# A change to a kernel

A Trainium2 kernel in raw Bass. Each change is traced through the code before it is run; then its result is given, and at the end why.

## The inputs

From the reference program:

~~~python
D_MODEL = 2048
BATCH = 1
SEQ = 256
DEPTH = 1
CHUNK = 64
N_META = 16
HEAD_DIM = 128
SB_HEADS = 8
FOX_HEADS = 8
SB_WIDTH = SB_HEADS * HEAD_DIM
FOX_WIDTH = FOX_HEADS * HEAD_DIM
MIX_WIDTH = SB_WIDTH + FOX_WIDTH
C_IN = 3 * SB_WIDTH + 4 * FOX_WIDTH + FOX_HEADS
Q_BLOCK = 128
PEER_HEADS = 8
PEER_TOPK = 16
N_KEYS = 128
N_EXPERTS = N_KEYS * N_KEYS
D_KEY = 256
PEER_BLOCK = 128
EPS = 1e-6
N_ATTN_HEADS = 8
ATTN_WIDTH = N_ATTN_HEADS * HEAD_DIM
MOBA_BLOCK = 256
MOBA_TOPK = 3
Q_CHUNK = 32
ROPE_THETA = 10000.0
SSM_WIDTH = D_MODEL // 2
SSM_GROUP = 16
SSM_GROUPS = SSM_WIDTH // SSM_GROUP
SSM_STATE = 64
FFN_HIDDEN = 5632
CONV_WIDTH = 3
N_BRANCHES = 2
N_MOD = 6
IN_WIDTH = 3 * ATTN_WIDTH + SSM_WIDTH + N_BRANCHES * D_MODEL
NEG_INF = -1e30
_drawn_inputs = setup_inputs
def setup_inputs(seed=0):
    out = dict(first_inputs(seed))
    for name, value in second_inputs(seed + 1).items():
        if name != "x":
            out[name + "_2"] = value
    return out
def setup_inputs(seed=0):
    import zlib
    import numpy as np
    out = dict(_drawn_inputs(seed))
    spreads = {}
    factors = {'fox_q_gain': 4.75,
     'fox_k_gain': 5.353,
     'sb_out_gain': 2.991,
     'fox_out_gain': 4.491,
     'norm_ffn': 2.714,
     'b_mod_2': 7.94,
     'norm1_g_2': 8.0,
     'q_norm_g_2': 8.0,
     'k_norm_g_2': 8.0,
     'ssm_lambda_re_2': 64.0,
     'ssm_lambda_im_2': 64.0,
     'ssm_log_dt_2': 64.0,
     'ssm_b_re_2': 64.0,
     'ssm_b_im_2': 64.0,
     'ssm_c_re_2': 64.0,
     'ssm_c_im_2': 64.0,
     'w_glu_2': 3.336,
     'b_glu_2': 196.793,
     'norm2_g_2': 8.0,
     'conv_b_2': 33.473}
    for name, (base, spread) in spreads.items():
        noise = np.random.default_rng([zlib.crc32(name.encode()), seed]).standard_normal(out[name].shape)
        drawn = base * np.exp(spread * noise) if base else spread * noise
        out[name] = __import__('jax').numpy.asarray(drawn.astype(out[name].dtype))
    for name, factor in factors.items():
        out[name] = (out[name] * factor).astype(out[name].dtype)
    return out
~~~

## The kernel

This version passes the check below. Parts that the changes do not touch are left out, as marked.

~~~python
from contextlib import ExitStack, contextmanager
import numpy as np
import concourse.bass as bass
from concourse import mybir
F32 = mybir.dt.float32
F32R = mybir.dt.float32r
I32 = mybir.dt.int32
U32 = mybir.dt.uint32
ALU = mybir.AluOpType
ACT = mybir.ActivationFunctionType
AX = mybir.AxisListType
P = 128
# ... lines 13 to 26 left out
N_SUB = 128
# ... lines 28 to 44 left out
STREAM = [("w_in", 112), ("w_out", 32), ("w_query", 32), ("peer_u", 256), ("peer_v", 256), ("w_in_2", 128),
          ("w_glu", 8), ("w_attn_br", 16), ("w_ssm_br", 16), ("w_out_2", 32), ("w_up", 176), ("w_down", 88)]
FIRST = {}
_n = 0
for _name, _halves in STREAM:
    FIRST[_name] = _n
# ... lines 51 to 53 left out
class Steps:
    def __init__(self, eng, sem):
        self.eng, self.sem, self.done, self.turn = eng, sem, 0, 0
    def link(self, ins):
        ins.then_inc(self.sem, 1)
        self.done += 1
        self.eng.wait_ge(self.sem, self.turn + self.done)
    @contextmanager
    def loop(self, turns, links, first=0):
        with self.eng.Fori(first, turns) as i:
            self.done -= first * links
            before, self.turn = self.done, i * links
            yield i
            assert self.done - before == links, (self.done - before, links)
            self.turn = 0
            self.done = before + links * turns
def quarter(q):
    return slice(q * HALF // 2, (q + 1) * HALF // 2)
def build(nc, d, out):
    ctx = ExitStack()
    with ctx:
# ... lines 75 to 149 left out
        ga = region(0, N_SUB, SEQ)
        TAIL = 88
        qx = region(TAIL * SEQ, 16, SEQ)
        sx = region((TAIL + 16) * SEQ, 2, 16, N_SUB)
# ... lines 154 to 204 left out
        x1_saved, x1_back, x0_again = sem("x1_saved"), sem("x1_back"), sem("x0_again")
# ... lines 206 to 234 left out
        sb_z, sb_soft, sb_vt, sb_v, sb_log, sb_after, sb_logw, sb_expw, sb_out, sb_free, sb_squared, sb_added, sb_summed = (
            sem("sb_" + n) for n in "z soft vt v log after logw expw out free squared added summed".split())
# ... lines 237 to 239 left out
        ma_staged, ma_scores, ma_v, ma_max, ma_exp, ma_p, ma_pt, ma_ptc, ma_out = (
            sem("ma_" + n) for n in "staged scores v max exp p pt ptc out".split())
# ... lines 242 to 246 left out
        row_ready, best_ready, best_exp, picks_done, picks_turned, picks_ready = (
            sem("pk_" + n) for n in "row best exp done turned ready".split())
        cols_hot, rows_hot, gates_done, gates_used, gelu_used = (
            sem("g_" + n) for n in "cols rows done used gelu".split())
# ... lines 251 to 253 left out
        ang_ready, sin_ready, rot_sq, swapped, rot_done = (sem("r_" + n) for n in "ang sin sq swapped done".split())
# ... lines 255 to 271 left out
        def _(sp):
# ... lines 273 to 276 left out
            for name, halves in STREAM:
                with sp.Fori(0, halves // RING) as g:
# ... lines 279 to 286 left out
        def _(pool):
# ... lines 288 to 307 left out
            with pool.Fori(0, MOD_EARLY) as part:
# ... lines 309 to 337 left out
            with pool.Fori(MOD_FIRST, N_MOD) as part:
# ... lines 339 to 342 left out
            pool.wait_ge(stage_lo, N_SUB)
# ... lines 344 to 350 left out
        def _(pe):
# ... lines 352 to 355 left out
            def dense(name, chunk0, width, turns=None, inputs=None):
                first, n = turns or (0, dict(STREAM)[name] // 8)
                if inputs is not None:
                    dense_turn(name, chunk0, width, first, inputs=inputs)
                    first += 1
                with pe.Fori(first, n) as g:
# ... lines 362 to 381 left out
            def dense_turn(name, chunk0, width, g, after=None, inputs=None, halves=None, shift=0):
                h0_ = FIRST[name]
                o = KEYS - width
                if True:
                    for c in range(4):
                        pe.wait_ge(banks_free, g * 4 + (chunk0 + c + 1))
                        for half in range(2):
                            for kc in range(8):
                                if kc % 4 == 0:
                                    pe.wait_ge(lo_ready, g * 16 + 2 * (RING + h0_ + 2 * c + half) + kc // 4 + 1)
                                    if inputs is not None and c == 0:
                                        pe.wait_ge(in_ready, inputs + 2 * half + kc // 4 + 1)
                                at_ = slice(kc * P, (kc + 1) * P)
                                hi, lo = (hhi[:, half * 8:, o:], hlo[:, half * 8:, o:]) if halves is None else halves[half]
                                last = three(PS[:, (c + shift) % 4, 0:width], whi[:, half, at_], wlo[:, half, at_], hi[:, kc, :], lo[:, kc, :],
                                             half == 0 and kc == 0, half == 1 and kc == 7)
                                if kc % 4 == 3:
                                    last.then_inc(quarters_used, 1)
                        if after is not None:
                            after(c)
            def dense_step(name, chunk0, c, inputs=None, width=SEQ):
# ... lines 403 to 405 left out
                for half in range(2):
                    for kc in range(8):
                        if kc % 4 == 0:
                            pe.wait_ge(lo_ready, 2 * (RING + h0_ + 2 * c + half) + kc // 4 + 1)
                            if inputs is not None:
                                pe.wait_ge(in_ready, inputs + 2 * half + kc // 4 + 1)
                        at_ = slice(kc * P, (kc + 1) * P)
                        last = three(PS[:, c % 2, 0:width], whi[:, half, at_], wlo[:, half, at_],
                                     hhi[:, half * 8 + kc, o:], hlo[:, half * 8 + kc, o:],
                                     half == 0 and kc == 0, half == 1 and kc == 7)
                        if kc % 4 == 3:
                            last.then_inc(quarters_used, 1)
            def dense_half(name, chunk0, base, hi=hhi[:, :, META:], lo=hlo[:, :, META:]):
                h0_ = FIRST[name]
                with pe.Fori(0, dict(STREAM)[name] // 8) as g:
                    for c in range(8):
                        pe.wait_ge(banks_free, g * 8 + (chunk0 + c + 1))
                        for kc in range(8):
                            if kc % 4 == 0:
                                pe.wait_ge(lo_ready, g * 16 + 2 * (RING + h0_ + c) + kc // 4 + 1)
                            at_ = slice(kc * P, (kc + 1) * P)
                            last = three(PS[:, (c + 2) % 4, 0:SEQ], whi[:, c % 2, at_], wlo[:, c % 2, at_],
                                         hi[:, base + kc, :], lo[:, base + kc, :], kc == 0, kc == 7)
                            if kc % 4 == 3:
                                last.then_inc(quarters_used, 1)
            def spread(name, turns, first, staged):
                h0_ = FIRST[name]
                def body(g, opening):
                    for b in range(4):
                        pe.wait_ge(stage_lo, g * 4 + (staged + b + 1))
                        for half in range(2):
                            if opening and b == 0 and half == 1:
                                pe.wait_ge(banks_free, 4 + 336 + 2 * FC)
                            for m in range(8):
                                if m % 4 == 0:
                                    pe.wait_ge(lo_ready, g * 16 + 2 * (RING + h0_ + 2 * b + half) + m // 4 + 1)
                                mm = half * 8 + m
                                at_ = slice(m * P, (m + 1) * P)
                                last = three(PS[:, (mm // 2 + 4) % 8, (mm % 2) * SEQ:(mm % 2 + 1) * SEQ], whi[:, half, at_],
                                             wlo[:, half, at_], hhi[:, b % 2, META:], hlo[:, b % 2, META:],
                                             opening and b == 0 and mm % 2 == 0, False, skip_group_check=True)
                                if m % 4 == 3:
                                    last.then_inc(quarters_used, 1)
                if first:
# ... lines 450 to 458 stand in the diff
                        for half in range(2):
                            for q in range(2):
                                pe.wait_ge(lo_ready, g * 16 + 2 * (RING + h0_ + 2 * b + half) + q + 1)
                                for t in range(2):
                                    o_ = slice(META + t * P, META + (t + 1) * P)
                                    bank = PS[:, t * 4 + half * 2 + q, :]
                                    pe.matmul(bank, hhi[:, b % 2, o_], whi[:, half, quarter(q)], start=opens, stop=False, skip_group_check=True)
                                    pe.matmul(bank, hhi[:, b % 2, o_], wlo[:, half, quarter(q)], start=False, stop=False, skip_group_check=True)
# ... lines 467 to 475 stand in the diff
                                     start=True, stop=True)
                last.then_inc(mod_summed, 1)
            pe.wait_ge(consts_ready, 2)
            for g in range(4):
                pe.wait_ge(squares, g + 1)
                for q in range(4):
                    last = pe.matmul(PS[32 * q:32 * q + 32, 7, 0:KEYS], ones[:, 0:32], sq0[:, 4 * g + q, :], start=g == 0, stop=g == 3)
            last.then_inc(sums_by_four, 1)
            pe.wait_ge(sums_kept, 1)
            pe.matmul(PS[:, 6, 0:KEYS], ones[:, :], rstd[:, 1, :], start=True, stop=True).then_inc(sums, 1)
            def fox_scores(h):
                pe.wait_ge(qk_ready, 2 * h + 2)
                pe.wait_ge(fa_ptc, 2 * h)
                for t in range(2):
                    n = META + P if t == 0 else KEYS
                    z = PS[:, 2, 0:n] if t == 0 else PS[:, 2, META + P:META + P + n]
                    pe.matmul(z, fox_q[:, h, META + t * P:META + (t + 1) * P], fox_k[:, h, 0:n], start=True, stop=False)
                    last = pe.matmul(z, ident[0:HEADS, h:h + 1].to_broadcast([HEADS, P]), negf[:, 0:n], start=False, stop=True)
                last.then_inc(fa_scores, 1)
            def fox_values_turned(h):
                pe.wait_ge(banks_free, 4 + 16 + h + 1)
                for k in range(2):
                    pe.transpose(PS[:, 3, k * P:(k + 1) * P], fox_v[:, h, META + k * P:META + (k + 1) * P], ident[:, :])
                pe.transpose(PS[0:META, 3, 2 * P:3 * P], fox_v[:, h, 0:META], ident[:, :]).then_inc(fa_vt, 1)
            def fox_weights_turned(h):
                pe.wait_ge(fa_p, h + 1)
                pe.wait_ge(fa_v, 2 * h + 2)
                second = META + P
                for k, at_ in enumerate((META, second + META, second + META + P)):
                    pe.transpose(PS[:, 2, k * P:(k + 1) * P], fox_P[:, at_:at_ + P], ident[:, :])
                for t, at_ in enumerate((0, second)):
                    last = pe.transpose(PS[0:META, 3, t * P:(t + 1) * P], fox_P[:, at_:at_ + META], ident[:, :])
                last.then_inc(fa_pt, 1)
# ... lines 509 to 599 left out
            for n in range(KC):
                pe.wait_ge(banks_free, 56 + n + 1)
                for half in range(2):
                    hi, lo = (fox_hi, fox_lo) if half == 0 else (hhi[:, 0:8, META:], hlo[:, 0:8, META:])
                    for kc in range(8):
                        if kc % 4 == 0:
                            pe.wait_ge(lo_ready, 2 * (RING + FIRST["w_out"] + 2 * n + half) + kc // 4 + 1)
                            if n == 0:
                                pe.wait_ge(in_ready, SPLITS["h"] + 2 * half + kc // 4 + 1)
                        at_ = slice(kc * P, (kc + 1) * P)
                        last = three(PS[:, (n + 2) % 4, 0:SEQ], whi[:, half, at_], wlo[:, half, at_], hi[:, kc, :], lo[:, kc, :],
                                     half == 0 and kc == 0, half == 1 and kc == 7)
# ... lines 612 to 614 left out
            sum_squares(sq0[:, :, META:], squares_mid, added_mid)
            dense("w_query", 72, SEQ, inputs=SPLITS["merged"])
            pe.wait_ge(banks_free, 4 + 88)
            pe.wait_ge(keys_in, 16)
            for n in range(8):
                t, q4 = n // 4, n % 4
                for k in range(4):
                    hp = q4 * 4 + k
                    last = pe.matmul(PS[:, n, k * P:(k + 1) * P], qx[:, hp, t * P:(t + 1) * P],
                                     keysx[:, hp * P:(hp + 1) * P], start=True, stop=True)
                last.then_inc(sx_done, 1)
            pe.wait_ge(sx_copied, 8)
            pe.wait_ge(modw_used, MOD_FIRST * KC + MOD_RING)
            dense_turn("peer_u", 88, SEQ, 0, lambda k: sum_mod(modmid, 4 * k, 4 * k + 4, 0, 7))
            dense("peer_u", 88, SEQ, (1, GATED // 4))
            pe.wait_ge(picks_done, 48)
            for n in range(6):
                pe.transpose(PS[:, 4 + n // 4, (n % 4) * P:(n % 4 + 1) * P], sel[:, n % 3, n // 3, :],
                             ident[:, :]).then_inc(picks_turned, 1)
            def gate_sums(bank, rows, cols):
                for k in range(4):
                    last = pe.matmul(PS[:, bank, k * P:(k + 1) * P], rows[:, k, :], cols[:, k, :], start=True, stop=True)
                last.then_inc(gates_done, 1)
            with pe.Fori(GATED // 4, N_SUB // 4) as g:
                def gates_beside(k):
                    pe.wait_ge(rows_hot, g * 4 + (k + 1 - GATED))
                    pe.wait_ge(cols_hot, g * 4 + (k + 1 - GATED))
                    pe.wait_ge(gates_used, g * 4 + (k + 1 - GATED))
                    gate_sums(4 + k, rows_one, cols_one)
                dense_turn("peer_u", 88, SEQ, g, gates_beside)
            for k in range(4):
                pe.wait_ge(rows_hot, BESIDE + min(k + 1, 2))
                pe.wait_ge(cols_hot, BESIDE + k + 1)
# ... lines 648 to 655 stand in the diff
                    for t in range(2):
# ... lines 657 to 662 stand in the diff
            last.then_inc(sums, 1)
            pe.wait_ge(modw_used, N_MOD * KC + MOD_RING)
            for n in range(5):
                sum_mod(modlate.rearrange("p a b -> p (a b)"), 8 * n, 8 * n + 8, 0, 7)
            def project(n):
                pe.wait_ge(bc_in[n % 2], 16 * (n // 2) + 16)
                pe.wait_ge(banks_free, 4 + 216 + n + 1)
                pe.wait_ge(bc_used, n)
                for q in range(4):
                    for part in range(2):
                        last = pe.matmul(PS[:, 2 + q, part * SEQ:(part + 1) * SEQ], bst[32 * q:32 * q + 32, n % 2, part, :],
                                         p2[32 * q:32 * q + 32, 24 + n, :], start=True, stop=True)
                last.then_inc(s5_bu, 1)
            def read_out(n):
                p, q_, ta, tb = s5_set[n % 2]
                pe.wait_ge(s5_x, n + 1)
                pe.wait_ge(s5_ys, n)
                for k, (part, of) in enumerate(((0, ta), (2, tb), (1, q_), (1, p))):
                    for q in range(4):
                        last = pe.matmul(PS[32 * q:32 * q + 32, 6, 0:SEQ], cc[:, part, 4 * n + q, :], of[:, q, :],
                                         start=k == 0, stop=k == 3)
                last.then_inc(s5_y, 1)
            def spread_two(r):
                if r == 0:
                    pe.wait_ge(head_rstd, 2)
                else:
                    pe.wait_ge(qk_ready, 16 + r)
                for k in range(2):
                    n = QK_ROUNDS[r] + k
                    last = pe.matmul(PS[:, 7, k * SEQ:(k + 1) * SEQ], spread_of(n),
                                     rstd[:, 0, 0:SEQ], start=True, stop=True)
                last.then_inc(head_wide, 1)
            def swap_two(r):
# ... lines 696 to 756 left out
            for c in range(64):
                dense_step("w_in_2", 216, c, SPLITS["h2"] if c == 0 else None)
# ... lines 759 to 768 left out
            def early_chunk(g, c):
                pe.wait_ge(banks_free, 336 + 4 * g + c + (3 if g == 0 and c < 2 else 1))
                for kc in range(KC):
                    half = kc // 8
                    if kc % 4 == 0:
                        pe.wait_ge(lo_ready, 2 * (RING + FIRST["w_up"] + 8 * g + 2 * c + half) + kc // 4 % 2 + 1)
# ... lines 775 to 777 left out
                    last = three(PS[:, c, 0:SEQ + 2], whi[:, half, at_], wlo[:, half, at_], early[:, 0, kc, 0:SEQ + 2],
# ... lines 779 to 788 left out
            spread("w_down", FC // 4, True, N_SUB)
        @block.scalar
        def _(sc):
# ... lines 792 to 800 left out
            def copy_out(name, chunk0, tiles, at, dst, func, width):
                with sc.Fori(0, tiles // 4) as g:
# ... lines 803 to 806 left out
            def copy_squares(name, dst, squares_to, width, turns=(0, 4)):
                with sc.Fori(*turns) as g:
# ... lines 809 to 816 left out
            def split_only(name, tiles):
                with sc.Fori(0, tiles // 4) as g:
                    for k in range(4):
                        split(g, FIRST[name], 2 * k + 2)
            def split_input(n, src, base, group, o, shift=None):
                for k in range(src.shape[1] // group):
                    sc.wait_ge(in_f32, n + k + 1)
                    if shift is not None:
# ... lines 825 to 830 left out
            def spread_in(name, turns, of, staged, last, lead=0, of_lead=None, beside=None):
                def body(g, end, of, to=None):
                    for k in range(4):
                        if not (end and k == 3):
                            sc.wait_ge(quarters_used, g * 16 + 2 * (PAIRS + FIRST[name] + 2 * k))
                            f(hhi[:, (k + 1) % 2, META:], to if to is not None and k == 3 else of(g * 4 + (k + 1)),
                              ACT.Copy).then_inc(stage_hi, 1)
                        if not (end and last and k == 3):
                            split(g, FIRST[name], 2 * k + 2)
                if lead:
                    f(hhi[:, 0, META:], of_lead(0), ACT.Copy).then_inc(stage_hi, 1)
                    with sc.Fori(0, lead - 1) as g:
                        body(g, False, of_lead)
                    body(lead - 1, False, of_lead, of(4 * lead))
                    sc.wait_ge(stage_lo, 4 * lead)
                    sc.dma_start(x2[:, :, :], d["x1"]).then_inc(x1_back, 16)
                if beside is not None:
                    for g in range(lead, 9):
                        body(g, False, of)
                        beside(g)
                    lead = 9
                with sc.Fori(lead, turns - 1) as g:
                    body(g, False, of)
                body(turns - 1, True, of)
# ... lines 855 to 868 left out
            def split_quarter(m, q):
                if q == 0:
                    sc.wait_ge(raw_in[m % RING], 16 * (m // RING + 1))
                sc.wait_ge(quarters_used, 2 * m + q + 1)
                f(whi[:, m % PAIRS, quarter(q)], raw[:, m % RING, quarter(q)], ACT.Copy).then_inc(hi_ready, 1)
            def split_half(m):
                for q in range(2):
                    split_quarter(m, q)
# ... lines 877 to 964 left out
            with sc.Fori(0, 4) as g:
# ... lines 966 to 980 left out
            def gelus(g, start, k):
                split(g, FIRST["peer_u"] + 2 * start, 2 * k + 2)
                sc.wait_ge(quarters_used, g * 16 + 2 * (PAIRS + FIRST["peer_u"] + 2 * (start + k + 1)))
                f(ga[:, g * 4 + (start + k), :], PS[:, k, 0:SEQ], ACT.Gelu).then_inc(banks_free, 1)
            def gelu_out(start, turns):
                with sc.Fori(0, turns) as g:
# ... lines 987 to 1000 left out
            with sc.Fori(0, 15) as u:
# ... lines 1002 to 1005 left out
            for c in range(GATED, N_SUB):
                b = c - GATED
                if b > 0:
                    sc.wait_ge(gates_done, b)
                for k in range(4):
                    i = f(rows_one[:, k, :], ramp[:, 0:P], ACT.Abs, scale=-1.0, bias=picked[:, 0, 4 * b + k:4 * b + k + 1])
                s.link(i)
                f(rows_one, rows_one, ACT.Relu, scale=-1.0, bias=1.0).then_inc(rows_hot, 1)
                split(0, FIRST["peer_u"], 2 * c + 2)
                sc.wait_ge(quarters_used, 2 * (PAIRS + FIRST["peer_u"] + 2 * (c + 1)))
                if b > 0:
                    if b > 1:
                        sc.wait_ge(gelu_used, b - 1)
                    f(scrap[:, 0:4 * b], PS[:, c % 4, 0:4 * b], ACT.Gelu)
                f(ga[:, c, 4 * b:], PS[:, c % 4, 4 * b:SEQ], ACT.Gelu).then_inc(banks_free, 1)
            sc.wait_ge(quarters_used, 2 * (PAIRS + FIRST["peer_v"]))
            for k in range(2):
                for t in range(4):
                    token = 4 * (BESIDE + k) + t
                    i = f(rows_end[:, k, t, :], ramp[:, 0:P], ACT.Abs, scale=-1.0, bias=picked[:, 0, token:token + 1])
                s.link(i)
                f(rows_end[:, k, :, :], rows_end[:, k, :, :], ACT.Relu, scale=-1.0, bias=1.0).then_inc(rows_hot, 1)
            sc.wait_ge(gates_used, 4 + SEQ // 4)
            def state_steps(g):
                if g == 4:
                    sc.wait_ge(x1_saved, 16)
                    sc.dma_start(convw, d["convw"]).then_inc(lam_in, 16)
                    sc.dma_start(posi, d["pos"]).then_inc(lam_in, 16)
                    sc.dma_start(lamp[:, 0:3, :], d["lam"]).then_inc(lam_in, 16)
                if g == 5:
                    sc.wait_ge(lam_in, 48)
                    f(lamp[:, 2, :], lamp[:, 2, :], ACT.Exp).then_inc(lam_a, 1)
                elif g == 7:
                    sc.wait_ge(lam_b, 1)
                    f(lamp[:, 3, :], lamp[:, 3, :], ACT.Exp).then_inc(lam_c, 1)
                    f(lam_sin, lamp[:, 4, :], ACT.Sin).then_inc(lam_c, 1)
# ... lines 1042 to 1053 stand in the diff
                if n >= 2 and at == 0:
                    sc.wait_ge(s5_x, n - 1)
                if at < 2:
                    for q in (2 * at, 2 * at + 1):
                        i = f(s5_sin[n % 2][:, q, :], ramp[:, :], ACT.Copy, scale=lamp[:, 2, 4 * n + q:4 * n + q + 1])
                    if at == 1:
                        s.link(i)
                elif at == 2:
                    f(s5_cos[n % 2], s5_sin[n % 2], ACT.Copy, bias=ROUND).then_inc(s5_raw, 1)
            def sines(n, part, at):
                cos, sin = s5_cos[n % 2], s5_sin[n % 2]
                if part == 0 and at == 0:
                    sc.wait_ge(s5_angr, n + 1)
                    f(cos, sin, ACT.Sin, scale=PI_BELOW)
                elif part == 0 and at == 1:
                    s.link(f(sin, sin, ACT.Sin, scale=-2 * PI_BELOW))
                elif part == 1 and at == 0:
                    s.link(f(cos, cos, ACT.Square))
                elif part == 1 and at == 1:
                    f(cos, cos, ACT.Copy, scale=-2.0, bias=1.0).then_inc(s5_sinr, 1)
            def between(c, at):
                n, k = divmod(c, 5)
                if k == 1 and n < 8:
                    turns(n, at)
                if k in (3, 4) and n < 8:
                    sines(n, k - 3, at)
            def beside_in_2(c):
                if c == 1:
                    sc.wait_ge(in_ready, SPLITS["h3"])
                    sc.wait_ge(ang_ready, 1)
                    f(sinr, angr, ACT.Sin)
                    s.link(f(cosr, angr, ACT.Sin, scale=0.5))
                    f(cosr, cosr, ACT.Square).then_inc(sin_ready, 1)
                if c == 49:
# ... lines 1088 to 1108 left out
            for c in range(64):
                beside_in_2(c)
                for at in range(4):
                    split_quarter(FIRST["w_in_2"] + 2 * c + 2 + at // 2, at % 2)
# ... lines 1113 to 1115 left out
                sc.wait_ge(quarters_used, 2 * (PAIRS + FIRST["w_in_2"] + 2 * (c + 1)))
# ... lines 1117 to 1179 left out
            for c in range(EARLY + 4):
                split_quarter(FIRST["w_up"] + 2 * c + 2, 0)
                split_quarter(FIRST["w_up"] + 2 * c + 2, 1)
                if c % 2 == 1 and c >= 3:
                    silu(c - 2)
                split_quarter(FIRST["w_up"] + 2 * c + 3, 0)
# ... lines 1186 to 1193 left out
                split_quarter(FIRST["w_up"] + 2 * c + 3, 1)
# ... lines 1195 to 1212 left out
            with sc.Fori(EARLY // 4 + 1, 21) as g:
# ... lines 1214 to 1216 left out
            spread_in("w_down", FC // 4, lambda j: act[:, j, :], N_SUB, True)
        @block.vector
        def _(dv):
# ... lines 1220 to 1232 left out
            def split_only(name, tiles):
                with dv.Fori(0, tiles // 4) as g:
# ... lines 1235 to 1242 left out
            def spread_in(name, turns, of, staged, last, lead=0, of_lead=None, beside=None):
                def body(g, end, of, to=None, beside=None):
                    for k in range(4):
                        if not (end and k == 3):
                            dv.wait_ge(stage_hi, g * 4 + (staged + k + 2))
                            dv.tensor_tensor(hlo[:, (k + 1) % 2, META:],
                                             to if to is not None and k == 3 else of(g * 4 + (k + 1)), hhi[:, (k + 1) % 2, META:],
                                             ALU.subtract).then_inc(stage_lo, 1)
                        if not (end and last and k == 3):
                            split(g, FIRST[name], 2 * k + 2)
                        if beside is not None:
                            beside(g, k)
                if lead:
                    dv.wait_ge(stage_hi, staged + 1)
                    dv.tensor_tensor(hlo[:, 0, META:], of_lead(0), hhi[:, 0, META:], ALU.subtract).then_inc(stage_lo, 1)
                    with dv.Fori(0, lead - 1) as g:
                        body(g, False, of_lead)
                    body(lead - 1, False, of_lead, of(4 * lead))
                if beside is not None:
                    for g in range(lead, turns - 1):
                        body(g, False, of, None, beside)
                else:
                    with dv.Fori(lead, turns - 1) as g:
                        body(g, False, of)
                body(turns - 1, True, of)
            def normalise(turn, width, x, h, group0, gain, shift=None, bank=7):
# ... lines 1269 to 1280 left out
                def low(k):
                    dv.wait_ge(in_hi, group0 + k + 1)
                    if shift is None:
# ... lines 1284 to 1338 left out
            def split_quarter(m, q):
                dv.wait_ge(hi_ready, 2 * m + q + 1)
                dv.tensor_tensor(wlo[:, m % PAIRS, quarter(q)], raw[:, m % RING, quarter(q)],
                                 whi[:, m % PAIRS, quarter(q)], ALU.subtract).then_inc(lo_ready, 1)
            def split_half(m):
                for q in range(2):
                    split_quarter(m, q)
# ... lines 1346 to 1458 left out
            with dv.Fori(0, 4) as g:
# ... lines 1460 to 1477 left out
            with s.loop(16, 27) as u:
                low(u, 0)
                dv.wait_ge(row_ready, u + 1)
                for side, v in ((0, v1), (1, v2)):
                    a = st[:, side * N_SUB:(side + 1) * N_SUB]
                    b = st2[:, side * N_SUB:(side + 1) * N_SUB]
# ... lines 1484 to 1533 left out
            with dv.Fori(16, GATED // 4) as g:
# ... lines 1535 to 1550 left out
            def apply_gates(b, made):
                dv.wait_ge(gates_done, b + 1)
                of = PS[:, 4 + b % 4, :].rearrange("p (t j) -> p j t", t=4)
                i = dv.tensor_tensor(ga[:, 0:made, 4 * b:4 * b + 4], ga[:, 0:made, 4 * b:4 * b + 4], of[:, 0:made, :], ALU.mult)
                if made < N_SUB:
                    i = dv.tensor_copy(ga[:, made:, 4 * b:4 * b + 4], of[:, made:, :])
                i.then_inc(gates_used, 1)
            def gate_late(c):
                n = 4 * (c - GATED)
                dv.wait_ge(gates_used, 4 + c - GATED)
                dv.tensor_tensor(ga[:, c, 0:n], ga[:, c, 0:n], scrap[:, 0:n], ALU.mult).then_inc(gelu_used, 1)
            for c in range(GATED, N_SUB):
# ... lines 1563 to 1572 left out
            dv.wait_ge(quarters_used, 2 * (PAIRS + FIRST["peer_v"]))
# ... lines 1574 to 1581 left out
            gate_late(N_SUB - 1)
            apply_gates(BESIDE - 1, N_SUB)
            dv.wait_ge(gelu_used, BESIDE - 1)
            for k in range(4):
                apply_gates(BESIDE + k, N_SUB)
# ... lines 1587 to 1592 left out
            def beside_values(g, k):
                if g == 6 and k == 3:
                    dv.wait_ge(lam_a, 1)
                    link(dv.tensor_tensor(mag, lr, dt, ALU.mult))
                    link(dv.tensor_tensor(phi, li, dt, ALU.mult))
                    link(dv.tensor_scalar(t[0], phi, INV_2PI, None, ALU.mult))
                    reduce_angle(phi, t[0]).then_inc(lam_b, 1)
                if g == 8 and k == 3:
                    dv.wait_ge(lam_c, 3)
                    link(dv.tensor_tensor(t[0], sh, sh, ALU.mult))
                    link(dv.tensor_tensor(t[0], t[0], mag, ALU.mult))
                    link(dv.tensor_scalar(t[1], mag, -1.0, None, ALU.add))
                    link(dv.scalar_tensor_tensor(t[0], t[0], -2.0, t[1], ALU.mult, ALU.add))
                    link(dv.tensor_tensor(t[1], mag, sn, ALU.mult))
                    link(dv.tensor_tensor(t[2], lr, lr, ALU.mult))
                    link(dv.tensor_tensor(t[3], li, li, ALU.mult))
                    link(dv.tensor_tensor(t[2], t[2], t[3], ALU.add))
                    link(dv.reciprocal(t[3], t[2]))
                    link(dv.tensor_tensor(cre, t[0], lr, ALU.mult))
                    link(dv.tensor_tensor(t[2], t[1], li, ALU.mult))
                    link(dv.tensor_tensor(cre, cre, t[2], ALU.add))
                    link(dv.tensor_tensor(cre, cre, t[3], ALU.mult))
                    link(dv.tensor_tensor(cim, t[1], lr, ALU.mult))
                    link(dv.tensor_tensor(t[2], t[0], li, ALU.mult))
                    link(dv.tensor_tensor(cim, cim, t[2], ALU.subtract))
                    link(dv.tensor_tensor(cim, cim, t[3], ALU.mult))
                    link(dv.tensor_scalar(dt, phi, INV_2PI, None, ALU.mult))
                    dv.memset(small[:, 26:27], 0.0).then_inc(s5_lam, 1)
                if 14 <= g < 30 and k < 3:
                    part, kc = divmod(3 * (g - 14) + k, KC)
                    acc, row = modlate[:, part, :], modring_late[:, kc % MOD_RING, :]
                    part += MOD_FIRST
                    dv.wait_ge(modw_in[kc % MOD_RING], part * (KC // MOD_RING * 16) + (kc // MOD_RING + 1) * 16)
                    dv.wait_ge(modw_used, part * KC + kc + MOD_RING)
                    if kc == 0:
                        i = dv.tensor_scalar(acc, row, small[:, 8:9], None, ALU.mult)
                    else:
# ... lines 1630 to 1645 stand in the diff
            def coefficients(c):
                if c == 1:
                    dv.wait_ge(c_in, 16)
                    dv.tensor_tensor(cc[:, 0, :, :], cr, across(cre), ALU.mult)
                    dv.tensor_tensor(cc[:, 1, :, :], cr, across(cim), ALU.mult)
                    dv.tensor_tensor(ct[:, 0, :, :], ci, across(cim), ALU.mult)
                elif c == 2:
                    link(dv.tensor_tensor(ct[:, 1, :, :], ci, across(cre), ALU.mult))
                elif c == 3:
                    dv.tensor_tensor(cc[:, 2, :, :], ct[:, 0, :, :], cc[:, 0, :, :], ALU.subtract)
                    dv.tensor_tensor(cc[:, 0, :, :], cc[:, 0, :, :], ct[:, 0, :, :], ALU.subtract)
                else:
                    link(dv.scalar_tensor_tensor(cc[:, 1, :, :], cc[:, 1, :, :], -1.0, ct[:, 1, :, :], ALU.mult, ALU.subtract))
            def turns_left(n):
                sin, cos = s5_sin[n % 2], s5_cos[n % 2]
                dv.wait_ge(s5_raw, n + 1)
                dv.scalar_tensor_tensor(sin, cos, -ROUND, sin, ALU.add, ALU.subtract).then_inc(s5_angr, 1)
            bre, bim = PS[:, 2:6, 0:SEQ], PS[:, 2:6, SEQ:]
            def scan_step(n, k, at):
                cos, sin = s5_cos[n % 2], s5_sin[n % 2]
                p, q_, ta, tb = s5_set[n % 2]
                decay = lambda q: mag[:, 4 * n + q:4 * n + q + 1].to_broadcast([P, SEQ])
                if k == 0 and at == 0:
                    if n >= 2:
                        dv.wait_ge(s5_y, n - 1)
                    dv.wait_ge(s5_sinr, n + 1)
                    dv.wait_ge(s5_bu, n + 1)
                    dv.tensor_tensor(p, cos, bre, ALU.mult)
                elif k == 0 and at == 1:
                    dv.tensor_tensor(ta, sin, bim, ALU.mult)
                elif k == 0 and at == 2:
                    link(dv.tensor_tensor(q_, cos, bim, ALU.mult))
                elif k == 1 and at == 0:
                    dv.tensor_tensor(tb, sin, bre, ALU.mult).then_inc(bc_used, 1)
# ... lines 1680 to 1785 left out
            for c in range(64):
                beside_in_2(c)
                for at in range(4):
                    split_quarter(FIRST["w_in_2"] + 2 * c + 2 + at // 2, at % 2)
# ... lines 1790 to 1818 left out
            for k in range(16):
                split_quarter(FIRST["w_ssm_br"] + k + 2, 0)
                if k < 15:
                    split_quarter(FIRST["w_ssm_br"] + k + 2, 1)
# ... lines 1823 to 1834 left out
            split_quarter(FIRST["w_ssm_br"] + 17, 1)
# ... lines 1836 to 1877 left out
            for c in range(EARLY + 4):
                split_quarter(FIRST["w_up"] + 2 * c + 2, 0)
                split_quarter(FIRST["w_up"] + 2 * c + 2, 1)
# ... lines 1881 to 1890 left out
                split_quarter(FIRST["w_up"] + 2 * c + 3, 0)
                if 5 <= c < 5 + KC:
                    low_part(c - 5)
                split_quarter(FIRST["w_up"] + 2 * c + 3, 1)
# ... lines 1895 to 1901 left out
            def up_turn(g, end=False):
                for k in range(4):
                    if end and k == 3:
                        dv.wait_ge(stage_hi, N_SUB + 1)
# ... lines 1906 to 1920 left out
            spread_in("w_down", FC // 4, lambda j: act[:, j, :], N_SUB, True)
# ... lines 1922 to 1928 left out
def kernel(x, meta_tokens, norm_mix, w_in, b_forget, fox_q_gain, fox_k_gain, sb_out_gain, fox_out_gain, w_out,
           norm_ffn, peer_w_query, peer_sub_keys, peer_u, peer_v, c_2, positions_2, w_mod_2, b_mod_2, norm1_g_2,
           w_in_2, q_norm_g_2, k_norm_g_2, ssm_lambda_re_2, ssm_lambda_im_2, ssm_log_dt_2, ssm_b_re_2, ssm_b_im_2,
# ... lines 1932 to 1945 left out
    half = P // 2
    freq = (np.float32(10000.0) ** (-np.arange(half, dtype=np.float32) / np.float32(half))).astype(np.float32)
# ... lines 1948 to 1961 left out
    a["keys"] = np.asarray(peer_sub_keys)[0].reshape(16 * N_SUB, P).T
    a["peer_u"] = np.asarray(peer_u)[0]
    a["peer_u"] = a["peer_u"].reshape(N_SUB, N_SUB, 2, 8, P).transpose(1, 2, 4, 3, 0).reshape(-1, P, HALF)
    a["peer_v"] = np.asarray(peer_v)[0].reshape(N_SUB, N_SUB, D).transpose(1, 0, 2)
    a["peer_v"] = rows_of(np.roll(a["peer_v"], 16, axis=0))
    a["w_mod"] = np.asarray(w_mod_2)[0].reshape(KC, P, N_MOD, D).transpose(2, 0, 1, 3).reshape(N_MOD * KC, P, D)
    order = list(range(24, 32)) + list(range(24)) + list(range(32, 64))
    a["w_in_2"] = chunks(np.asarray(w_in_2)[0].reshape(D, 64, P)[:, order].reshape(D, 64 * P))
# ... lines 1970 to 1978 left out
    lam.append(np.repeat(np.asarray(ssm_log_dt_2)[0].reshape(32, 2), half, axis=1).T)
    a["lam"] = np.stack(lam, axis=1)
    s5_b = np.zeros((8, 4, 2, 16, 2, 2, half), np.float32)
    s5_c = np.zeros((8, 2, half, 2, 4, 2, 16), np.float32)
    for part, (b, c) in enumerate(((ssm_b_re_2, ssm_c_re_2), (ssm_b_im_2, ssm_c_im_2))):
        b = np.asarray(b)[0].reshape(8, 4, 2, half, 16)
        c = np.asarray(c)[0].reshape(8, 4, 2, 16, half)
# ... lines 1986 to 2001 left out
~~~

## The check

Each version is built for the chip and then run in the instruction-level simulator with its race detector on. The run must end, and the outputs must be finite and agree with the reference within bounds. A version can fail by a data race, a semaphore race, a deadlock, NaN or inf, wrong values, a read of memory that it has not written, or a refusal by the build. The simulator fills memory that was never written with NaN and refuses most reads of bytes that still belong to an earlier tile.

## Change 1, to the kernel above

~~~diff
--- before.py
+++ after.py
@@ -450,9 +450,9 @@
                     body(0, True)
                 with pe.Fori(1 if first else 0, turns) as g:
                     body(g, False)
-            def spread_tokens(name, turns, staged):
+            def spread_tokens(name, turns, staged, closing):
                 h0_ = FIRST[name]
-                def body(g, opening):
+                def body(g, opening, after=None):
                     for b in range(4):
                         opens = opening and b == 0
                         pe.wait_ge(stage_lo, g * 4 + (staged + b + 1))
@@ -467,9 +467,12 @@
                                     last = pe.matmul(bank, hlo[:, b % 2, o_], whi[:, half, quarter(q)], start=False,
                                                      stop=False, skip_group_check=True)
                                 last.then_inc(quarters_used, 1)
+                                if after is not None and b == 3:
+                                    after(2 * half + q)
                 body(0, True)
-                with pe.Fori(1, turns) as g:
+                with pe.Fori(1, turns - 1) as g:
                     body(g, False)
+                body(turns - 1, False, closing)
             def sum_mod(acc, n0, n1, at, bank=6):
                 for n in range(n0, n1):
                     last = pe.matmul(PS[:, bank, at + n:at + n + 1], acc[:, n * P:(n + 1) * P], ones[:, 0:1],
@@ -648,8 +651,7 @@
                 pe.wait_ge(gates_used, BESIDE + k + 1)
                 gate_sums(4 + k, rows_end[:, k, :, :], cols_end[:, k, :, :])
             pe.wait_ge(gates_used, 4 + SEQ // 4)
-            spread_tokens("peer_v", N_SUB // 4, 0)
-            for q in range(4):
+            def turn_sums(q):
                 pe.wait_ge(acc_copied_a, q + 1)
                 pe.wait_ge(acc_copied_v, q + 1)
                 for c in range(4 * q, 4 * q + 4):
@@ -657,6 +659,12 @@
                         last = pe.transpose(PS[:, (c // 2 % 2) * 4 + q, (c % 2) * SEQ + t * P:(c % 2) * SEQ + (t + 1) * P],
                                             acc_t[:, t, c * P:(c + 1) * P], ident[:, :])
                 last.then_inc(acc_turned, 1)
+            def turn_sums_behind(done):
+                if done > 0:
+                    turn_sums(done - 1)
+                if done == 3:
+                    turn_sums(3)
+            spread_tokens("peer_v", N_SUB // 4, 0, turn_sums_behind)
             for c in range(KC):
                 pe.wait_ge(squares_pv, c // 4 + 1)
                 last = pe.matmul(PS[:, 0, 0:SEQ], ones[:, :], sqb[:, c, :], start=c == 0, stop=c == KC - 1)
@@ -1042,12 +1050,20 @@
                     f(lam_sinh, lamp[:, 4, :], ACT.Sin, scale=0.5).then_inc(lam_c, 1)
             spread_in("peer_v", N_SUB // 4, lambda j: ga[:, j - 16, :], 0, False, 4, lambda j: ga[:, j + 112, :], state_steps)
             sc.wait_ge(modw_used, N_MOD * KC + MOD_RING)
-            for q in range(4):
+            def sums_out(q):
                 sc.wait_ge(quarters_used, 2 * (PAIRS + FIRST["w_in_2"]) - 3 + q)
                 f(acc_t[:, 0, q * 512:(q + 1) * 512], PS[:, q, :], ACT.Copy).then_inc(acc_copied_a, 1)
-            for q in range(4):
+            def square_four(q):
                 sc.wait_ge(x2_ready, q + 1)
                 f(sqb[:, 4 * q:4 * q + 4, :], x2[:, 4 * q:4 * q + 4, :], ACT.Square).then_inc(squares_pv, 1)
+            sums_out(0)
+            sums_out(1)
+            sums_out(2)
+            square_four(0)
+            sums_out(3)
+            square_four(1)
+            square_four(2)
+            square_four(3)
             root(3)
             split_input(SPLITS["h2"], h2b, 0, 4, META, lambda c: mod[:, c:c + 1])
             def turns(n, at):
@@ -1630,16 +1646,24 @@
                         i = dv.scalar_tensor_tensor(acc, row, small[:, 8 + kc:9 + kc], acc, ALU.mult, ALU.add)
                     i.then_inc(modw_used, 1)
             spread_in("peer_v", N_SUB // 4, lambda j: ga[:, j - 16, :], 0, False, 4, lambda j: ga[:, j + 112, :], beside_values)
-            for q in range(4):
+            def sums_out(q):
                 dv.wait_ge(quarters_used, 2 * (PAIRS + FIRST["w_in_2"]) - 3 + q)
                 move(acc_t[:, 1, q * 512:(q + 1) * 512], PS[:, 4 + q, :]).then_inc(acc_copied_v, 1)
-            dv.wait_ge(x1_back, 16)
-            for q in range(4):
+            def add_four(q):
                 dv.wait_ge(acc_turned, q + 1)
                 for a in range(2):
                     part = x2[:, 4 * q + 2 * a:4 * q + 2 * a + 2, :]
                     i = dv.tensor_tensor(part, part, PS[:, 4 * a + q, :].rearrange("p (b t) -> p b t", b=2), ALU.add)
                 i.then_inc(x2_ready, 1)
+            sums_out(0)
+            sums_out(1)
+            dv.wait_ge(x1_back, 16)
+            add_four(0)
+            sums_out(2)
+            add_four(1)
+            sums_out(3)
+            add_four(2)
+            add_four(3)
             normalise(3, SEQ, x2, h2b, SPLITS["h2"], lambda c: gmod[:, c:c + 1], lambda c: mod[:, c:c + 1], 0)
             across = lambda v: v.unsqueeze(2).to_broadcast([P, 32, 32])
             cr, ci = cst[:, 0, :, :], cst[:, 1, :, :]
~~~

### Trace

1. The diff, hunk by hunk.
- Hunk 1, PE: `spread_tokens` gains `closing`, and `body` gains `after`.
- Hunk 2, PE: `after(2 * half + q)` follows `last.then_inc(quarters_used, 1)` when `b == 3`. The `Fori` ends at `turns - 1` and the last turn is unrolled.
- Hunks 3 and 4, PE: the transpose loop becomes `turn_sums(q)`, called inside the last turn. It touches `acc_copied_a`, `acc_copied_v`, `acc_turned`, `acc_t` and banks q and 4+q.
- Hunk 5, ScalarE: bank copies into `acc_t[:, 0]` and squares of `x2` into `sqb` are interleaved.
- Hunk 6, VectorE: bank copies into `acc_t[:, 1]` and adds into `x2` are interleaved, and the `x1_back` wait moves.

2. Counts. `turns` = 128/4 = 32. The turns are g=0 (opening), g=1..30 in the `Fori`, and g=31 unrolled, so there are still 32 of them. Each turn gives 16 increments. Let B = 2·(PAIRS + FIRST["w_in_2"]). `peer_v` directly precedes `w_in_2` in `STREAM`. The wait before `peer_v`, `2 * (PAIRS + FIRST["peer_v"])`, has the same form, and 32·16 = 512 = 2·256 closes the gap, so B is the count at the end of `peer_v`. In g=31, b=3, the quarters j = 2·half+q = 0..3 bring the count to B−3, B−2, B−1, B. This matches `- 3 + q` in both `sums_out`. Quarter j writes banks `t * 4 + j`, that is j and 4+j, for the last time.

3. New PE order: M0, M1, T0, M2, T1, M3, T2, T3. M_j waits on `lo_ready`, and M0 also on `stage_lo` ≥ 128. T_q waits for both copy semaphores ≥ q+1.

4. Does a transpose clear the written-bits of a bank that is still accumulating? The Trainium skill, PSUM page, states that a `first_mm` write clears bits only in the 2 KiB bank that holds its output. T0 covers c=0..3: `(c // 2 % 2) * 4 + 0` gives banks 0, 0, 4, 4, at columns 0..511. T1 uses banks 1 and 5, T2 uses 2 and 6, T3 uses 3 and 7. T0 comes after M1, while M2 and M3 write banks 2, 6, 3 and 7. T1 comes after M2, and only M3 is left, on banks 3 and 7. No open group shares a bank with a transpose.

5. Can PE stall on a copy that sits behind work which needs a later M? On ScalarE and VectorE, `sums_out` follows the whole of `spread_in("peer_v", ..., False, ...)`. With `last` False, the final body still runs `split(g, FIRST[name], 2 * k + 2)` at k=3. That splits stream halves FIRST+256 and FIRST+257, the first two of `w_in_2`. The bodies of both `split` functions are left out. The printed `split_quarter` shows the rule: `sc.wait_ge(quarters_used, 2 * m + q + 1)` before it overwrites `whi[:, m % PAIRS, quarter(q)]`.

6. Running that rule. The waits of the form `2 * (PAIRS + FIRST[...])` put the initial credit at 2·PAIRS. PE indexes `whi[:, half]` with half 0 and 1, and the split runs two halves ahead, which gives PAIRS = 2. With F = FIRST["w_in_2"], B = 2F+4.
- m=F, q=0: 2F+1 = B−3, which needs M0.
- m=F, q=1: B−2, which needs M1.
- m=F+1, q=0: 2F+3 = B−1, which needs M2.
- m=F+1, q=1: B, which needs M3.

7. Does the finding hold without the unseen body? Three printed facts fix it.
- The ScalarE loop over `w_in_2` starts at `FIRST["w_in_2"] + 2 * c + 2`, so halves F and F+1 are split earlier. The `last=False` tail of `spread_in` is that place, while `w_down` passes True because nothing follows it.
- Half F+1 overwrites `whi[:, 1, :]`. M2 reads `whi[:, 1, quarter(0)]` and M3 reads `whi[:, 1, quarter(1)]`.
- Any ordered split of F+1 must therefore follow the completion of M2 and M3, and `quarters_used` signals those.

8. The cycle. The Trainium skill, PSUM page, states that the ScalarE and VectorE queues are strict FIFO. ScalarE reaches `sums_out(0)` only after the split of half F+1, which waits for `quarters_used` ≥ B−1 and then ≥ B. PE issues M0 and M1, which bring the count to B−2. It then enters `turn_sums(0)` through `after(1)` and blocks at `pe.wait_ge(acc_copied_a, 1)`. That increment comes only from ScalarE's `sums_out(0)`. M2 is behind this wait in the PE stream, so the count stays at B−2. ScalarE waits for B−1 and PE waits for ScalarE. Before the change all four M ran ahead of the first `acc_copied_a` wait, so the split always got its count.

9. VectorE is held too. Its final `split` waits on `hi_ready` for half F+1 (`2 * m + q + 1` in the printed `split_quarter`), which ScalarE never raises. `acc_copied_v` therefore stays at 0 as well, a second blocked edge into T0.

10. Is a race met before the stall? Up to M1 the instruction streams of all three engines match the earlier order, with the same waits, apart from the unrolling of g=31. That unrolling turns register expressions into the constants g·16 = 496 and g·4 = 124. No copy, transpose, add or square of the new order executes before the stall.

11. The remaining interleave, taken on its own.
- VectorE's `add_four(0)` waits for `acc_turned` ≥ 1 (T0), which needs `sums_out(0)` on both engines, already issued.
- `sums_out(2)` needs M2, which follows T0, and `add_four(1)` needs T1, which needs only copies 0 and 1.
- ScalarE's `square_four(0)` needs `x2_ready` ≥ 1 from `add_four(0)`, which does not depend on ScalarE's `sums_out(3)`.
- T3 needs that copy, which comes after `square_four(0)`, so this chain has no cycle.
- Bank reads are ordered: `add_four(q)` reads banks q and 4+q behind `acc_turned`, and T_q sits behind both copies.
- The placement of `acc_t` and `sqb` is left out, so an overlap between them cannot be tested.

12. Legality. The operands, engines and shapes of the moved instructions are unchanged. The unrolled turn adds about 100 matmuls and no memory, so a refusal by the build is not expected.

13. Weighing. The cycle of step 8 does not depend on timing: PE stops at `acc_copied_a` ≥ 1 with `quarters_used` at B−2, while ScalarE's prefetch split of half F+1 needs B−1 before it can reach the copy. It is met on every schedule and precedes every reordered access, so it ranks above any possible overlap of `sqb` and `acc_t`. The forecast is a deadlock in the last turn of `peer_v`.

Verdict before the run: it deadlocks (chance of passing: 4 in 100).

### Result

The version deadlocked.

~~~text
DeadlockException: Deadlock detected!
simulate(): machine quiescent with 11 timeline(s) still parked — deadlock:
  Core 0: ACT waits for PE, PE waits for ACT.
  The program has branches, so an instruction said to be still to come may never run.
  Core 0: ACT is stuck at I-18441 (Activation, kernel.py:808): quarters_used (Sem106) is 1378 and must be >= 1379. PE I-7224 (Matmult, kernel.py:467) would add 1, but comes 14 instructions after I-7209, where PE is stuck; 529 more instructions would add to it.
  Core 0: PE is stuck at I-7209 (EventSemaphore, just before kernel.py:659): acc_copied_a (Sem250) is 0 and must be >= 1. ACT I-18446 (Activation, kernel.py:1055) would add 1, but comes 3 instructions after I-18441, where ACT is stuck; 3 more instructions would add to it.
  Core 0: PL is stuck at I-1098 (DMACopy, kernel.py:348): s5_bcused (Sem226) is 0 and must be >= 1. DVE I-25120 (TensorTensor, kernel.py:1703) would add 1, but comes 100 instructions after I-24966, where DVE is stuck; 7 more ins
~~~

## Trying a fix

Step 8 found this cycle, with step 9 holding VectorE. `quarters_used` 1378 is B-2; ACT's 1379 is B-1, for half F+1, quarter 0. PE lacks `acc_copied_a` 1. Both engines must copy each finished bank before splitting the `w_in_2` quarter whose count lies behind a transpose.

~~~diff
--- before.py
+++ after.py
@@ -1049,5 +1049,5 @@
                     f(lam_sin, lamp[:, 4, :], ACT.Sin).then_inc(lam_c, 1)
                     f(lam_sinh, lamp[:, 4, :], ACT.Sin, scale=0.5).then_inc(lam_c, 1)
-            spread_in("peer_v", N_SUB // 4, lambda j: ga[:, j - 16, :], 0, False, 4, lambda j: ga[:, j + 112, :], state_steps)
+            spread_in("peer_v", N_SUB // 4, lambda j: ga[:, j - 16, :], 0, True, 4, lambda j: ga[:, j + 112, :], state_steps)
             sc.wait_ge(modw_used, N_MOD * KC + MOD_RING)
             def sums_out(q):
@@ -1058,8 +1058,12 @@
                 f(sqb[:, 4 * q:4 * q + 4, :], x2[:, 4 * q:4 * q + 4, :], ACT.Square).then_inc(squares_pv, 1)
             sums_out(0)
+            split_quarter(FIRST["w_in_2"], 0)
             sums_out(1)
+            split_quarter(FIRST["w_in_2"], 1)
             sums_out(2)
+            split_quarter(FIRST["w_in_2"] + 1, 0)
             square_four(0)
             sums_out(3)
+            split_quarter(FIRST["w_in_2"] + 1, 1)
             square_four(1)
             square_four(2)
@@ -1646,5 +1650,5 @@
                         i = dv.scalar_tensor_tensor(acc, row, small[:, 8 + kc:9 + kc], acc, ALU.mult, ALU.add)
                     i.then_inc(modw_used, 1)
-            spread_in("peer_v", N_SUB // 4, lambda j: ga[:, j - 16, :], 0, False, 4, lambda j: ga[:, j + 112, :], beside_values)
+            spread_in("peer_v", N_SUB // 4, lambda j: ga[:, j - 16, :], 0, True, 4, lambda j: ga[:, j + 112, :], beside_values)
             def sums_out(q):
                 dv.wait_ge(quarters_used, 2 * (PAIRS + FIRST["w_in_2"]) - 3 + q)
@@ -1657,10 +1661,14 @@
                 i.then_inc(x2_ready, 1)
             sums_out(0)
+            split_quarter(FIRST["w_in_2"], 0)
             sums_out(1)
+            split_quarter(FIRST["w_in_2"], 1)
             dv.wait_ge(x1_back, 16)
             add_four(0)
             sums_out(2)
+            split_quarter(FIRST["w_in_2"] + 1, 0)
             add_four(1)
             sums_out(3)
+            split_quarter(FIRST["w_in_2"] + 1, 1)
             add_four(2)
             add_four(3)
~~~

Each copy needs only its own quarter, and each split follows the copy of the same count, so T0 gets both copies before anything asks for M2. Passing True drops the last split of two halves, likely F and F+1, and four `split_quarter` calls per engine restore the totals of `hi_ready` and `lo_ready`. The new risk is a race that the deadlock hid: `square_four(0)` may now run beside M3, and the placement of `sqb` is left out. Passing is likely. Chance of passing: 80 in 100.

The patched version passed the check.

The run confirms that the cycle is gone and that the totals of `hi_ready` and `lo_ready` fit; the patched version was not run on a chip. The patch cures the fault and keeps the interleave, but puts the splits of half F behind copies they did not need. "must copy each finished bank" is too strong: M2 needs only T0, hence copy 0. The dropped split was read from a left-out body.

## Why change 1 failed

The rule that decides the case comes from the code: each engine's wait blocks everything behind it in its own stream, so a signal must not sit behind a wait for work that its receiver issues only after waiting for that signal. The same False call stood in the passing kernel, where all four groups ran before PE's first `acc_copied_a` wait. A chip would hang too (not run): the Trainium skill, Debugging Trainium Hangs, names unsatisfiable waits as a cause.

The trace in hindsight. The forecast was right. Steps 6 to 8 decided it, and they hold. Steps 5, 6 and 9 rested on the left-out `split` bodies, and step 6 inferred `PAIRS` = 2; the counts in the message bear out both for ScalarE. The VectorE block on `hi_ready` in step 9 is likely, as its wait is not shown. The patched version keeps the interleave of step 11 and passes, which settles the doubt about `acc_t` and `sqb` for the simulator only.

To carry over. When a wait is moved ahead of work in the same stream that still increments a shared counter, list every wait the signalling engine passes before its increment, including the tail of a helper that prefetches the next weight, and compare each required count with the count at which the waiting engine now stops.
